# A change to a kernel

A Trainium2 kernel in raw Bass. Each change is traced through the code before it is run; then its result is given, and at the end why.

## The inputs

From the reference program:

~~~python
D_MODEL = 1024
BATCH = 1
SEQ = 512
DEPTH = 2
PLE_DIM = 256
N_A = DEPTH // 2
N_B = DEPTH - N_A
SB_HEAD_DIM = 64
SB_HEADS = D_MODEL // SB_HEAD_DIM
SB_WIDTH = SB_HEADS * SB_HEAD_DIM
DIFF_QK_DIM = 64
DIFF_V_DIM = 2 * DIFF_QK_DIM
DIFF_HEADS = D_MODEL // DIFF_V_DIM
DIFF_QK_WIDTH = DIFF_HEADS * DIFF_QK_DIM
DIFF_WIDTH = DIFF_HEADS * DIFF_V_DIM
N_BUCKETS = 32
MAX_DISTANCE = 128
BLOCK_Q = 128
EPS = 1e-6
NEG_INF = -1e30
kernel_name = "yoco_stickbreak_diffattn_hybrid"
_drawn_inputs = setup_inputs
def setup_inputs(seed: int = 0) -> dict:
    key = jax.random.key(seed)
    ks = jax.random.split(key, 18)
    def nrm(k, shape, scale):
        return jax.random.normal(k, shape, jnp.float32) * scale
    def gain(k, shape):
        return 1.0 + 0.02 * jax.random.normal(k, shape, jnp.float32)
    fan = D_MODEL ** -0.5
    return {
        "x": nrm(ks[0], (BATCH, SEQ, D_MODEL), 1.0),
        "p": nrm(ks[1], (DEPTH, BATCH, SEQ, PLE_DIM), 1.0),
        "attn_norm": gain(ks[2], (DEPTH, D_MODEL)),
        "w_in_a": nrm(ks[3], (N_A, D_MODEL, 4 * SB_WIDTH), fan),
        "w_out_a": nrm(ks[4], (N_A, SB_WIDTH, D_MODEL), SB_WIDTH ** -0.5),
        "kv_norm": gain(ks[5], (D_MODEL,)),
        "w_kv": nrm(ks[6], (D_MODEL, 2 * DIFF_QK_WIDTH + DIFF_WIDTH), fan),
        "w_q_b": nrm(ks[7], (N_B, D_MODEL, 2 * DIFF_QK_WIDTH + DIFF_WIDTH), fan),
        "diff_lambda": nrm(ks[8], (N_B, 4, DIFF_QK_DIM), 0.1),
        "diff_subln": gain(ks[9], (N_B, DIFF_V_DIM)),
        "w_out_b": nrm(ks[10], (N_B, DIFF_WIDTH, D_MODEL), DIFF_WIDTH ** -0.5),
        "rel_bias": nrm(ks[11], (N_BUCKETS, DIFF_HEADS), 0.5),
        "ple_norm": gain(ks[12], (DEPTH, D_MODEL)),
        "w_ple_proj": nrm(ks[13], (DEPTH, PLE_DIM, D_MODEL), PLE_DIM ** -0.5),
        "w_ple_gate": nrm(ks[14], (DEPTH, D_MODEL, D_MODEL), fan),
        "final_norm": gain(ks[15], (D_MODEL,)),
    }
def setup_inputs(seed=0):
    import zlib
    import numpy as np
    out = dict(_drawn_inputs(seed))
    spreads = {}
    factors = {'attn_norm': 3.943,
     'kv_norm': 6.016,
     'diff_subln': 25.184,
     'ple_norm': 41.932,
     'final_norm': 8.164}
    for name, (base, spread) in spreads.items():
        noise = np.random.default_rng([zlib.crc32(name.encode()), seed]).standard_normal(out[name].shape)
        drawn = base * np.exp(spread * noise) if base else spread * noise
        out[name] = __import__('jax').numpy.asarray(drawn.astype(out[name].dtype))
    for name, factor in factors.items():
        out[name] = (out[name] * factor).astype(out[name].dtype)
    return out
~~~

## The kernel

This version passes the check below. Parts that the changes do not touch are left out, as marked.

~~~python
from contextlib import ExitStack
import math
import numpy as np
import concourse.bass as bass
from concourse import mybir
F32 = mybir.dt.float32
F32R = mybir.dt.float32r
ALU = mybir.AluOpType
ACT = mybir.ActivationFunctionType
AX = mybir.AxisListType
D = 1024
S = 512
NT = D // 128
DP = 256
HEADS_A = 16
HEADS_B = 8
# ... lines 17 to 20 left out
UNIT = 1024
U_G, U_V, U_Q, U_O, U_P, U_T, U_LAYER = 0, 8, 16, 32, 40, 44, 52
R_G, R_Q, R_O, R_P, R_T, R_LAYER = 0, 8, 24, 32, 40, 48
# ... lines 24 to 27 left out
NGA = 3 * HEADS_A
NSB = 4 * HEADS_B
def build(nc, xT, pT, w_units, gains, subln, lamp, table, onehot, scratch, outT):
    with ExitStack() as ctx:
        def sb(name, shape, dt=F32, where=ctx):
            return where.enter_context(nc.sbuf_tensor(name, shape, dt))
        def sem(name):
            return ctx.enter_context(nc.semaphore(name))
        bank = [ctx.enter_context(nc.psum_tensor(f"bank{i}", [128, 512], F32)) for i in range(8)]
        h = sb("h", [128, NT * S])
        ph = [sb(f"split{i}_hi", [128, NT * S], F32R) for i in range(2)]
        pl = [sb(f"split{i}_lo", [128, NT * S], F32R) for i in range(2)]
        gp = sb("gp", [128, NT * S])
# ... lines 41 to 48 stand in the diff
        sq = sb("sq", [128, S])
        tmp = sb("tmp", [128, 2, S])
        ones = sb("ones", [128, 128])
        trif = sb("trif", [128, 128])
        gn = sb("gains_sb", [128, 6 * NT])
        sub = sb("subln_sb", [128, 1])
        lp = tmp[:, 0, 0:256].rearrange("p (a d) -> p a d", a=4)
        lpp = tmp[:, 1, 0:128].rearrange("p (a d) -> p a d", a=2)
        lam = sb("lam", [128, 4])
        tb = sb("table_sb", [NB + 1, HEADS_B])
# ... lines 59 to 64 stand in the diff
            asp = sb("sp", [128, 2, S], F32, tA)
            aw = sb("w_att", [128, 2, S], F32, tA)
            alh = sb("l_hi", [128, 4, S], F32R, tA)
            all_ = sb("l_lo", [128, 4, S], F32R, tA)
            awh = sb("wa_hi", [128, 2, S], F32R, tA)
# ... lines 70 to 82 stand in the diff
        brow = [gp[:, 2048:2048 + BW], gp[:, 3072:3072 + BW]]
        s_x = [sem(f"s_x{i}") for i in range(4)]
        s_cst = sem("s_cst")
        s_lp = sem("s_lp")
# ... lines 87 to 95 left out
        s_unit = sem("s_unit")
# ... lines 97 to 126 left out
        s_vp = sem("s_vp")
        s_og = sem("s_og")
        s_oh = sem("s_oh")
        s_ol = sem("s_ol")
# ... lines 131 to 144 left out
        s_bt = [sem(f"s_bt{i}") for i in range(2)]
        s_s = sem("s_s")
        s_ttr = sem("s_ttr")
        s_nm = sem("s_nm")
# ... lines 149 to 152 left out
        s_pr = sem("s_pr")
        s_tr = sem("s_tr")
        s_pth = sem("s_pth")
        s_pte = sem("s_pte")
        s_pv = sem("s_pv")
# ... lines 158 to 164 left out
        def X(which, k, part=slice(0, S)):
# ... lines 166 to 170 left out
        def repeat(eng, unrolled, n, body):
            if unrolled:
                for it in range(n):
                    body(it)
            else:
                with eng.Fori(0, n) as it:
                    body(it)
# ... lines 178 to 200 left out
        def _(pe):
            def mm3(out, lh, ll, rh, rl, start, stop, last=None):
                pe.matmul(out, lhsT=lh, rhs=rh, start=start, stop=False, skip_group_check=True)
                pe.matmul(out, lhsT=lh, rhs=rl, start=False, stop=False, skip_group_check=True)
                return pe.matmul(out, lhsT=ll, rhs=rh, start=False, stop=stop, skip_group_check=True)
            def product(slot, which, k, start, stop):
                c = slice(128 * k, 128 * k + 128)
                return mm3(bank[slot % 2][:, :], wh[:, slot, c], wl[:, slot, c],
                           X(ph[which], k), X(pl[which], k), start, stop)
            def open_unit(u, slot, r):
                pe.wait_ge(s_wl, u + 1)
                if not isinstance(r, int) or r >= 2:
                    pe.wait_ge(s_read, r - 1)
            def unit(u, slot, which, r, ready=None):
                open_unit(u, slot, r)
                for k in range(NT):
                    if ready is not None:
                        pe.wait_ge(ready[0], ready[1] + k + 1)
                    last = product(slot, which, k, k == 0, k == NT - 1)
                last.then_inc(s_unit, 1)
            def stat(v):
                pe.wait_ge(s_ss, 9 * (v + 1))
                pe.matmul(bank[6][:, :], lhsT=ones[:, :], rhs=ssq[:, :], start=True, stop=True)
                for i in range(4):
                    last = pe.matmul(bank[7][:, i:i + 1], lhsT=ssq[:, 128 * i:128 * i + 128],
                                     rhs=ones[:, 0:1], start=(i == 0), stop=True, skip_group_check=True)
                last.then_inc(s_stat, 1)
            def values(L):
                with pe.Fori(0, 2) as half:
                    pe.wait_ge(s_vl, half * 4 + (8 * L + 1))
                    for j in range(4):
                        pe.wait_ge(s_wl, half * 4 + (L * U_LAYER + U_V + j + 1))
                        for i in range(4):
                            rows = slice(128 * i, 128 * i + 128)
                            for kk in range(2):
                                k = 2 * j + kk
                                c = slice(512 * kk, 512 * kk + 512)
                                last = mm3(bank[2 + i][:, :], X(ph[0], k, rows), X(pl[0], k, rows),
# ... lines 239 to 242 left out
            def scores_a(a, am, P):
# ... lines 244 to 252 left out
                for n, (i, off) in enumerate(GROUPS[g]):
# ... lines 254 to 256 left out
                    last = mm3(o, kh[rows, par, kc], kl[rows, par, kc], qh[rows, par, qc], ql[rows, par, qc],
                               n == 0, True)
                last.then_inc(s_z, 1)
            def logsums(a, am):
# ... lines 261 to 263 left out
                for i, off in GROUPS[g]:
                    for j in range(i, 4):
# ... lines 266 to 271 left out
                        for part in (alh, all_):
                            last = pe.matmul(o, lhsT=st[:, :], rhs=part[:, slot, src:src + w], start=False,
                                             stop=True, skip_group_check=True)
                last.then_inc(s_tri, 1)
            def heads_a(a, am, P):
# ... lines 277 to 280 left out
                if g == 0:
                    if hd == 0:
                        pe.wait_ge(s_vp, P * 2)
                    pe.wait_ge(s_og, P * 2 + (hd - 2))
                for i, off in GROUPS[g]:
                    w = S - 128 * i
                    last = mm3(o[:, 128 * i:S], vph[:, par, i, :], vpl[:, par, i, :],
                               awh[:, am % 2, off:off + w], awl[:, am % 2, off:off + w], i == 3, True)
                last.then_inc(s_av, 1)
            def block_a(P, Pm, dense, attend):
                a0 = P * 6 - 6 if isinstance(P, int) else P * 6 + (-6)
                u0 = P * 2 + U_Q
                for l in range(6):
# ... lines 294 to 297 left out
                    if dense and l < 4:
                        c = l // 2
                        slot = (2 * Pm + c) % 4
                        if l % 2 == 0:
                            open_unit(u0 + c, slot, P * 2 + (R_Q + c))
                        for k in range(4 * (l % 2), 4 * (l % 2) + 4):
# ... lines 304 to 321 stand in the diff
                if hd >= 2:
                    pe.wait_ge(s_bst, 2 * hd - 2)
                pe.matmul(bank[b][:, :], lhsT=ones[0:NB + 1, :], rhs=toh[:, 0:512], start=True, stop=True)
                pe.matmul(bank[b + 1][:, 0:BW - 512], lhsT=ones[0:NB + 1, :], rhs=toh[:, 512:BW],
                          start=True, stop=True).then_inc(s_brow, 1)
            def scores_b(a, P):
                hd, i = a // 4, a % 4
                if a % 8 == 0:
                    pe.wait_ge(s_qk, 2 * HEADS_A // 2 + 4 * P)
                rows = slice(64 * (hd % 2), 64 * (hd % 2) + 64)
# ... lines 332 to 334 left out
                for side in range(2):
                    kh, kl = bqk[side]
                    qh, ql = bqk[2 + side]
                    if a >= 1:
                        pe.wait_ge(s_ttr, 2 * a - 1 + side)
                    mm3(bank[2 + side][:, 0:w], qh[rows, par, qc], ql[rows, par, qc],
                        kh[rows, par, 0:w], kl[rows, par, 0:w], True, True).then_inc(s_s, 1)
            PT = [(4, 0, 0), (5, 0, 512), (6, 0, 1024), (5, 384, 896)]
            def transposes(a):
                hd, i = a // 4, a % 4
                pe.wait_ge(s_pr, a + 1)
                if i == 0 and hd > 0:
                    pe.wait_ge(s_pte, 3 * hd)
                for j in range(i + 1):
                    if j == 2 and i == 2 and hd > 0:
# ... lines 350 to 366 stand in the diff
                pe.wait_ge(s_osq, hd + 1)
                pe.matmul(bank[6][:, :], lhsT=ones[:, :], rhs=sq[:, :], start=True, stop=True).then_inc(s_nst, 1)
            def block_b(P):
                for l in range(8):
# ... lines 371 to 376 stand in the diff
                            if k == 0:
                                open_unit(U_LAYER + U_Q + 4 * P + c, c, R_LAYER + R_Q + 4 * P + c)
                            last = product(c, 0, k, k == 0, k == NT - 1)
                            if k == NT - 1:
                                last.then_inc(s_unit, 1)
                    tail_b(a)
            def tail_b(a):
                if 2 <= a < NSB + 2:
# ... lines 385 to 389 left out
            def gate_project(L):
                v = 2 * L
                for n in range(NT):
                    unit(L * U_LAYER + U_G + n, n % 4, 0, L * R_LAYER + R_G + n,
                         (s_xl, 8 * v) if n == 0 else None)
                    if n == 0:
# ... lines 396 to 402 stand in the diff
                    pe.wait_ge(s_wl, base + U_P + n + 1)
                    for nn in range(2):
                        pe.wait_ge(s_read, L * R_LAYER + R_P + 2 * n + nn - 1)
                        for kk in range(2):
                            c = slice(128 * (2 * nn + kk), 128 * (2 * nn + kk) + 128)
                            last = mm3(bank[nn][:, :], wh[:, n, c], wl[:, n, c], fh[:, kk, :], fl[:, kk, :],
                                       kk == 0, kk == 1)
                        last.then_inc(s_ple if nn == 0 else s_unit, 1)
                stat(2 * L + 1)
                tiles(L, U_T, R_T, 1, (s_xl, 8 * (2 * L + 1)))
# ... lines 413 to 416 left out
            block_a(1, 1, True, True)
            with pe.Fori(1, 4) as it:
                block_a(it * 2, 0, True, True)
# ... lines 420 to 425 stand in the diff
            rest(0)
            gate_project(1)
            values(1)
            pe.wait_ge(s_idn, 2)
# ... lines 430 to 435 stand in the diff
        @block.scalar
        def _(act):
            def split_hi(u, slot, gain):
                if gain:
                    act.wait_ge(s_wg, u + (1 - U_LAYER))
                elif isinstance(u, int):
                    act.wait_ge(s_wd[slot % 2], 16 * (u // 2) + 16)
                act.wait_ge(s_unit, u - 3) if not isinstance(u, int) or u > 3 else None
                act.activation(wh[:, slot, :], wf[:, slot % 2, :], ACT.Copy).then_inc(s_wh, 1)
            def split_hi_loop(it, c, step, slot):
                act.wait_ge(s_wd[slot % 2], it * (8 * step) + (16 * (c // 2) + 16))
                act.wait_ge(s_unit, it * step + (c - 3))
                act.activation(wh[:, slot, :], wf[:, slot % 2, :], ACT.Copy).then_inc(s_wh, 1)
# ... lines 449 to 451 left out
            def norm(v):
                act.preload_act_table_set("natural_log_exp_and_others")
                act.wait_ge(s_stat, v + 1)
                act.activation(rms[:, :], bank[6][:, :], ACT.Ln, scale=1.0 / D, bias=EPS).then_inc(s_lnr, 1)
                act.activation(rmc[:, :], bank[7][:, 0:4], ACT.Ln, scale=1.0 / D, bias=EPS).then_inc(s_lnr, 1)
                act.wait_ge(s_lnr, 2 * v + 2)
                act.activation(rms[:, :], rms[:, :], ACT.Exp, scale=-0.5).then_inc(s_rms, 1)
                act.activation(rmc[:, :], rmc[:, :], ACT.Exp, scale=-0.5).then_inc(s_rms, 1)
            def gate_project(L):
                for n in range(NT):
                    u = L * U_LAYER + U_G + n
                    split_hi(u + 2, (u + 2) % 4, gained(u + 2))
                    if n == 0:
                        norm(2 * L)
                        if L == 0:
                            act.wait_ge(s_lam, 3)
                            act.activation(lam[:, 0:2], lam[:, 0:2], ACT.Exp).then_inc(s_lame, 1)
                        act.preload_act_table(ACT.Silu)
                    act.wait_ge(s_read, L * R_LAYER + R_G + n + 1)
                    if L == 1 and n == 0:
                        act.wait_ge(s_hg, NT)
                    act.activation(tile(gp, n), tmp[:, n % 2, :], ACT.Silu).then_inc(s_silu, 1)
            def values(L):
                act.wait_ge(s_rms, 4 * L + 2)
                for half in range(2):
                    for j in range(4):
                        c = L * U_LAYER + U_V + j + 2
                        slot = (j + 2) % 4
                        if L == 1:
                            act.wait_ge(s_wg, half * 4 + (c + 1 - U_LAYER))
                            act.wait_ge(s_unit, half * 4 + (c - 3))
# ... lines 483 to 485 left out
                    for i in range(4):
                        if i < 3:
                            act.wait_ge(s_vres, half * 3 + (6 * L + i + 1))
                        else:
                            act.wait_ge(s_unit, half * 4 + (L * U_LAYER + U_V + 4))
# ... lines 491 to 494 left out
            def slot_a(a, am, P, Pm, l, dense, attend):
                qh, ql, kh, kl = aqk
                last = isinstance(a, int) and a >= NGA
# ... lines 498 to 504 left out
                if attend and not last:
                    w = GCOLS[am % 3]
                    buf = asp[:, am % 2, 0:w]
# ... lines 508 to 510 left out
                    act.activation(buf, bank[2 + am % 4][:, 0:w], ACT.Abs).then_inc(s_abs, 1)
                if dense and l in (0, 2):
# ... lines 513 to 516 left out
                    else:
                        it, b = P_it[0]
                        split_hi_loop(it, c + 2 * b, 4, slot)
                if attend and not last:
                    act.wait_ge(s_abs, a + 1)
                    act.activation(buf, buf, ACT.Exp, scale=-1.0).then_inc(s_ex, 1)
                if dense and l in (2, 4):
                    which = l // 2 - 1
                    act.wait_ge(s_read, P * 2 + (R_Q + which + 1))
                    if not (isinstance(P, int) and P < 2):
                        act.wait_ge(s_z, P * 6 - 6)
                    act.activation((qh, kh)[which][:, Pm, :], tmp[:, which, :], ACT.Copy,
                                   scale=(0.125, 1.0)[which]).then_inc(s_qh, 1)
                if attend and not last:
                    act.wait_ge(s_ex, a + 1)
                    act.activation(buf, buf, ACT.Ln, bias=1.0).then_inc(s_ln, 1)
                if attend and not (isinstance(a, int) and (a < 2 or a > NGA + 1)):
# ... lines 534 to 538 left out
                    act.activation(aw[:, b % 2, 0:w], bank[2 + b % 4][:, 0:w], ACT.Exp).then_inc(s_we, 1)
            P_it = [None]
            def block_a(P, Pm, dense, attend):
                for l in range(6):
                    slot_a(P * 6 + (l - 6), (Pm * 6 + l - 6) % 12, P, Pm, l, dense, attend)
            def split_heads(L, p, done):
                act.wait_ge(s_unit, L * U_LAYER + U_O)
                act.wait_ge(s_og, done)
                act.activation(X(ph[0], p), tile(gp, p), ACT.Copy).then_inc(s_oh, 1)
            def out_project(L):
                v = 2 * L + 1
# ... lines 550 to 556 stand in the diff
                            act.activation(toh, oh, ACT.Copy, scale=tb[:, k:k + 1]).then_inc(s_toh, 1)
                        act.wait_ge(s_read, it * 4 + (L * R_LAYER + R_O + j + 1))
                        stream_hi(v, k, gcol(3 + L, k))
                        square(v, k, tile(h, k))
                        if L == 0:
                            act.wait_ge(s_bst, 2 * k + 2)
                            act.dma_start(scratch[k], brow[k % 2]).then_inc(s_bout[k % 2], 16)
                for it in range(2):
                    body(it)
            def embed(L):
                act.wait_ge(s_p, 16 * (L + 1))
                act.activation(psplit[L][0][:, :, :], pstage[L][:, :, :], ACT.Copy).then_inc(s_pfh, 1)
            def embed_gate(L):
# ... lines 570 to 575 left out
                for n in range(NT):
# ... lines 577 to 579 left out
                    act.wait_ge(s_read, L * R_LAYER + R_T + n + 1)
# ... lines 581 to 585 left out
            def slot_b(a):
                if a % 4 == 0 and 0 <= a < NSB:
                    hd = a // 4 + 1
                    if 2 <= hd < HEADS_B:
                        act.wait_ge(s_ttr, 8 * (hd - 1))
                        load_bias(hd)
                if 0 <= a < NSB:
                    i = a % 4
# ... lines 594 to 602 stand in the diff
                    act.wait_ge(s_tr, 4 * hd + 4)
                    if hd > 0:
                        act.wait_ge(s_pv, hd)
                    for b, c, w in ((4, 0, 512), (5, 512, 512), (6, 1024, 256)):
                        act.activation(pth[:, c:c + w], bank[b][:, 0:w], ACT.Copy).then_inc(s_pth, 1)
                if a >= 7 and (a - 7) % 4 == 0:
                    hd = (a - 7) // 4
                    act.wait_ge(s_pv, hd + 1)
# ... lines 611 to 616 stand in the diff
                    act.activation(ssq[:, :], bank[6][:, :], ACT.Ln, scale=1.0 / 128, bias=EPS)\
                       .then_inc(s_nln, 1)
                    act.wait_ge(s_nln, hd + 1)
                    act.activation(ssq[:, :], ssq[:, :], ACT.Exp, scale=-0.5).then_inc(s_nrm, 1)
            def load_bias(hd):
                src = scratch[hd].rearrange("p n -> (p n)")[127:127 + 128 * (BW - 1)]
                act.dma_start(bt[:, hd % 2, :], src.rearrange("(p n) -> p n", n=BW - 1)[:, 0:S])\
                   .then_inc(s_bt[hd % 2], 16)
            def dense_b(P, l):
                if P < 4:
# ... lines 627 to 630 left out
                    if l in (2, 3, 5, 6):
                        c = (2, 3, 5, 6).index(l)
                        act.wait_ge(s_read, R_LAYER + R_Q + 4 * P + c + 1)
                        if P >= 2:
                            act.wait_ge(s_s, 16 * (P - 1))
# ... lines 636 to 645 left out
            split_hi(1, 1, False)
# ... lines 647 to 651 left out
            with act.Fori(1, 4) as it:
                P_it[0] = (it, 0)
                block_a(it * 2, 0, True, True)
                P_it[0] = (it, 1)
                block_a(it * 2 + 1, 1, True, True)
# ... lines 657 to 662 stand in the diff
            split_heads(0, 7, 17)
            act.wait_ge(s_ol, NT)
            act.dma_start(pstage[0][:, :, :], pT[0].rearrange("k p t -> p k t")).then_inc(s_p, 16)
# ... lines 666 to 677 left out
            load_bias(1)
            values(1)
            for P in range(5):
# ... lines 681 to 691 stand in the diff
            out_project(1)
            embed(1)
            embed_gate(1)
            norm(4)
        @block.vector
        def _(dve):
            def split_lo(u, slot):
                dve.wait_ge(s_wh, u + 1)
                dve.tensor_tensor(wl[:, slot, :], wf[:, slot % 2, :], wh[:, slot, :], ALU.subtract)\
                   .then_inc(s_wl, 1)
# ... lines 702 to 705 left out
            def stream_lo(v, k, gain):
# ... lines 707 to 710 left out
                else:
                    dve.scalar_tensor_tensor(out, src, gain, hi, ALU.mult, ALU.subtract).then_inc(s_xl, 1)
            def add_squares(v, k):
                dve.wait_ge(s_sq, k + (8 * v + 1))
                dve.wait_ge(s_ss, k + (9 * v + 1))
                dve.tensor_tensor(ssq[:, :], ssq[:, :], sq[:, :], ALU.add).then_inc(s_ss, 1)
            def scaled(u, r, slot, t):
                dve.wait_ge(s_unit, u + 1)
                dve.tensor_tensor(tmp[:, t, :], bank[slot % 2][:, :], rms[:, :], ALU.mult).then_inc(s_read, 1)
            def gate_project(L):
                for n in range(NT):
# ... lines 722 to 725 left out
                    if n >= 2:
                        dve.wait_ge(s_silu, NT * L + n - 1)
                    scaled(u, r, n, n % 2)
            def values(L):
                dve.wait_ge(s_silu, NT * (L + 1))
                with dve.Fori(0, 2) as half:
# ... lines 732 to 734 left out
                    for i in range(4):
                        dst = bass.ds(half * 512 + 1024 * i, 512)
                        dve.wait_ge(s_vh, half * 4 + (8 * L + i + 1))
                        dve.scalar_tensor_tensor(pl[1][:, dst], bank[2 + i][:, :], rmc[:, i:i + 1],
                                                 ph[1][:, dst], ALU.mult, ALU.subtract).then_inc(s_vl, 1)
            def slot_a(a, am, P, Pm, l, dense, attend):
# ... lines 741 to 752 left out
                if dense and l in (3, 5):
                    which = (l - 3) // 2
                    dst, hi = (ql, kl)[which], (qh, kh)[which]
                    dve.wait_ge(s_qh, P * 2 + (which + 1))
                    dve.scalar_tensor_tensor(dst[:, Pm, :], tmp[:, which, :], (0.125, 1.0)[which],
                                             hi[:, Pm, :], ALU.mult, ALU.subtract).then_inc(s_qk, 1)
                if dense and l in (2, 4):
                    which = l // 2 - 1
                    scaled(P * 2 + (U_Q + which), None, which, which)
                if attend and not (isinstance(a, int) and a >= NGA):
                    w = GCOLS[am % 3]
                    buf = asp[:, am % 2, 0:w]
# ... lines 765 to 777 left out
            def head_out(a, hd, P, l):
# ... lines 779 to 782 left out
                dve.tensor_tensor(t, bank[6 + hd][rows, :], t, ALU.mult).then_inc(s_og, 1)
            def block_a(P, Pm, dense, attend):
                for l in range(6):
                    slot_a(P * 6 + (l - 6), (Pm * 6 + l - 6) % 12, P, Pm, l, dense, attend)
            def split_heads(L, p):
                dve.wait_ge(s_oh, NT * L + p + 1)
                dve.tensor_tensor(X(pl[0], p), tile(gp, p), X(ph[0], p), ALU.subtract).then_inc(s_ol, 1)
            def out_project(L):
                v = 2 * L + 1
                def body(it):
# ... lines 793 to 799 stand in the diff
                        add_squares(v, k)
                        if L == 0:
                            b = 2 + 2 * (k % 2)
                            dve.wait_ge(s_brow, k + 1)
                            if k >= 2:
# ... lines 805 to 811 stand in the diff
                                  ALU.subtract).then_inc(s_pfl, 1)
                if L == 0:
                    for i in range(2):
                        dve.wait_ge(s_bout[i], 16 * (HEADS_B // 2))
                for n in range(4):
                    u = L * U_LAYER + U_P + n
                    split_lo(u + 2, (u + 2) % 4)
                    for nn in range(2):
                        dve.wait_ge(s_ple if nn == 0 else s_unit, 4 * L + n + 1 if nn == 0 else u + 1)
                        dve.tensor_copy(tile(gp, 2 * n + nn), bank[nn][:, :]).then_inc(s_read, 1)
# ... lines 822 to 824 left out
                for n in range(NT):
# ... lines 826 to 830 left out
                    dve.wait_ge(s_sig, NT * L + n + 1)
                    dve.tensor_tensor(t, t, tile(gp, n), ALU.mult).then_inc(s_gm, 1)
                    dve.wait_ge(s_gm, NT * L + n + 1)
                    dve.tensor_tensor(tile(h, n), tile(h, n), t, ALU.add).then_inc(s_hg, 1)
# ... lines 835 to 837 left out
            def combine(a):
                i = a % 4
                w, c = 128 * i + 128, 8 * (a % 2)
                dve.wait_ge(s_e, 2 * a + 2)
                dve.reciprocal(small[:, c + 6:c + 8], small[:, c + 4:c + 6]).then_inc(s_rc, 1)
# ... lines 843 to 855 stand in the diff
                    hd = (a - 6) // 4
                    for n, (b, c, w) in enumerate(((4, 0, 512), (5, 512, 512), (6, 1024, 256))):
# ... lines 858 to 884 stand in the diff
                        u = U_LAYER + U_Q + 4 * P + (0, 2, 3, 5).index(l) + 2
                        split_lo(u, u % 4)
                    if l in (3, 4, 6, 7):
                        c = (3, 4, 6, 7).index(l)
                        dve.wait_ge(s_qh, 2 * (HEADS_A // 2) + 4 * P + c + 1)
                        dve.scalar_tensor_tensor(bqk[c][1][:, P % 2, :], tmp[:, c % 2, :], (1.0, 0.125)[c // 2],
                                                 bqk[c][0][:, P % 2, :], ALU.mult, ALU.subtract)\
                           .then_inc(s_qk, 1)
                    if l in (2, 3, 5, 6):
                        c = (2, 3, 5, 6).index(l)
                        scaled(U_LAYER + U_Q + 4 * P + c, None, c, c % 2)
            dve.memset(tb[NB:NB + 1, :], NEG).then_inc(s_tb0, 1)
            dve.wait_ge(s_trf, 2)
            dve.tensor_scalar(neg1[:, :], ones[:, :], -1.0, None, ALU.mult).then_inc(s_one, 1)
            dve.tensor_copy(tri[:, :], trif[:, :]).then_inc(s_one, 1)
            dve.memset(small[:, 0:8], 0.0).then_inc(s_vl, 1)
            dve.memset(small[:, 8:16], 0.0).then_inc(s_og, 1)
            clear(0)
            dve.wait_ge(s_lp, 32)
            dve.tensor_tensor(lpp, lp[:, 0:4:2, :], lp[:, 1:4:2, :], ALU.mult).then_inc(s_lam, 1)
            dve.wait_ge(s_lam, 1)
            dve.tensor_reduce(lam[:, 0:2], lpp, AX.X, ALU.add).then_inc(s_lam, 1)
            dve.tensor_scalar(sub[:, :], sub[:, :], 1.0 - LAM_INIT, None, ALU.mult).then_inc(s_lam, 1)
            dve.wait_ge(s_cst, 16)
            split_lo(0, 0)
            for k in range(NT):
                stream_lo(0, k, gcol(0, k))
                add_squares(0, k)
            split_lo(1, 1)
# ... lines 914 to 917 left out
            with dve.Fori(1, 4) as it:
                block_a(it * 2, 0, True, True)
                block_a(it * 2 + 1, 1, True, True)
# ... lines 921 to 926 stand in the diff
            split_heads(0, 7)
            clear(1)
            out_project(0)
# ... lines 930 to 933 left out
            dve.wait_ge(s_lam, 4)
            dve.tensor_scalar(lam[:, 3:4], lam[:, 2:3], -LAM_INIT, None, ALU.add).then_inc(s_lam, 1)
            values(1)
# ... lines 937 to 949 stand in the diff
            embed_gate(1)
            dve.wait_ge(s_rms, 10)
            for k in range(NT):
                dve.scalar_tensor_tensor(tile(h, k), tile(h, k), gcol(5, k), rms[:, :], ALU.mult, ALU.mult)\
                   .then_inc(s_fin, 1)
        @block.gpsimd
        def _(pool):
            pool.memset(ones[:, :], 1.0).then_inc(s_trf, 1)
            pool.memset(trif[:, :], -1.0).then_inc(s_t0, 1)
            pool.wait_ge(s_t0, 1)
            pool.affine_select(out=trif[:, :], in_=trif[:, :], compare_op=ALU.is_ge, fill=0.0, base=0,
                               pattern=[[-1, 128]], channel_multiplier=1).then_inc(s_trf, 1)
            pool.wait_ge(s_one, 2)
            pool.memset(trif[:, :], 0.0).then_inc(s_idn, 1)
# ... lines 964 to 966 left out
            def value_columns(n, slot):
                for src, dst in ((ph[1], vph), (pl[1], vpl)):
                    view = src[:, :].rearrange("p (i c) -> p i c", i=4)
                    pool.tensor_copy(dst[:, slot, :, :], view[:, :, bass.ds(n * 128, 128)]).then_inc(s_vp, 1)
# ... lines 971 to 974 left out
            def slot_a(a, am, P, Pm, l, copy):
# ... lines 976 to 983 left out
                if not (isinstance(a, int) and a >= NGA):
                    pool.wait_ge(s_sp, a + 1)
                    t, n = diagonal(asp[:, am % 2, :], am % 3)
                    pool.tensor_tensor(t, t, past[:, 0:n, :], ALU.mult).then_inc(s_ml, 1)
# ... lines 988 to 1002 left out
            with pool.Fori(1, 4) as it:
                block_a(it * 2, 0)
                block_a(it * 2 + 1, 1)
            block_a(8, 0, False)
            for a in range(NGA, NGA + 2):
                slot_a(a, a % 12, 9, 1, 1, False)
            def gain(u, g, per):
                k0 = 0 if per == 128 else 2 * (u % 4)
                t = wf[:, u % 2, :].rearrange("p (k c) -> p k c", c=per)
                n = UNIT // per
                pool.wait_ge(s_wd[u % 2], 16 * (u // 2) + 16)
# ... lines 1014 to 1020 stand in the diff
                gain(U_LAYER + U_G + n, 2, 128)
            for n in range(U_Q - U_V):
                gain(U_LAYER + U_V + n, 1, 512)
                if n < 4:
                    for m in range(2 * n, 2 * n + 2):
                        pool.wait_ge(s_silu, NT + m + 1)
                        if m == 0:
                            pool.wait_ge(s_lam, 3)
                        pool.tensor_scalar(tile(gp, m), tile(gp, m), sub[:, 0:1], None, ALU.mult).then_inc(s_silc, 1)
            q_units = [(U_LAYER + U_Q + n, 1 if n % 4 < 2 else 2) for n in range(16)]
# ... lines 1031 to 1050 stand in the diff
    n = np.maximum(dist, 0)
    nf = np.maximum(n, 1).astype(np.float32)
    half = NB // 2
    large = half + (np.log(nf / half) / np.float32(math.log(128 / half)) * (NB - half)).astype(np.int32)
# ... lines 1055 to 1100 left out
~~~

## The check

Each version is built for the chip and then run in the instruction-level simulator with its race detector on. The run must end, and the outputs must be finite and agree with the reference within bounds. A version can fail by a data race, a semaphore race, a deadlock, NaN or inf, wrong values, a read of memory that it has not written, or a refusal by the build. The simulator fills memory that was never written with NaN and refuses most reads of bytes that still belong to an earlier tile.

## Change 1, to the kernel above

~~~diff
--- before.py
+++ after.py
@@ -41,8 +41,6 @@
         wf = sb("w_f32", [128, 2, UNIT])
         wh = sb("w_hi", [128, 4, UNIT], F32R)
         wl = sb("w_lo", [128, 4, UNIT], F32R)
-        vph = sb("v_cols_hi", [128, 2, 4, 128], F32R)
-        vpl = sb("v_cols_lo", [128, 2, 4, 128], F32R)
         rms = sb("rms", [128, S])
         rmc = sb("rms_col", [128, 4])
         ssq = sb("ssq", [128, S])
@@ -59,6 +57,8 @@
         small = sb("small", [128, 16])
         tA, tB = ExitStack(), ExitStack()
         with tA:
+            vph = sb("v_cols_hi", [128, 2, 4, 128], F32R, tA)
+            vpl = sb("v_cols_lo", [128, 2, 4, 128], F32R, tA)
             neg1 = sb("neg1", [128, 128], F32R, tA)
             past = sb("past", [128, 2, 128], F32, tA)
             tri = sb("tri", [128, 128], F32R, tA)
@@ -70,13 +70,13 @@
             awl = sb("wa_lo", [128, 2, S], F32R, tA)
             aqk = [sb(n, [128, 2, S], F32R, tA) for n in ("a_qh", "a_ql", "a_kh", "a_kl")]
         with tB:
-            e1 = sb("e1", [128, 2, S], F32, tB)
-            e2 = sb("e2", [128, S], F32, tB)
+            e1 = sb("e1", [128, 4, S], F32, tB)
+            e2 = sb("e2", [128, 2, S], F32, tB)
             bt = sb("bias_tile", [128, 2, S], F32, tB)
             pth = sb("pt_hi", [128, 1280], F32R, tB)
             ptl = sb("pt_lo", [128, 1280], F32R, tB)
             bqk = [[sb(f"b_{n}{q}", [128, 2, S], F32R, tB) for q in "hl"] for n in ("k1", "k2", "q1", "q2")]
-        pstage = [asp, e1]
+        pstage = [asp, e2]
         psplit = [(aqk[0], aqk[1]), (bqk[0][0], bqk[0][1])]
         oh = gp[0:NB + 1, 0:BW]
         toh = gp[0:NB + 1, 1024:1024 + BW]
@@ -304,18 +304,23 @@
                             last = product(slot, 0, k, k == 0, k == NT - 1)
                         if l % 2:
                             last.then_inc(s_unit, 1)
+                    if not dense and l > 0:
+                        out_early(0, l - 1)
                     if attend and not (isinstance(a, int) and a < 2):
                         logsums(a - 2, (am - 2) % 12)
                     if attend and not (isinstance(a, int) and a < 3):
                         heads_a(a - 3, (am - 3) % 12, P if l >= 3 else P - 1)
-            def tiles(L, U, R, which, ready, after=None):
-                def body(it):
+            def tiles(L, U, R, which, ready):
+                with pe.Fori(0, 2) as it:
                     for j in range(4):
                         unit(it * 4 + (L * U_LAYER + U + j), j, which, it * 4 + (L * R_LAYER + R + j),
                              ready if j == 0 else None)
-                        if after:
-                            after(it * 4 + j)
-                repeat(pe, after is not None, 2, body)
+            def out_early(L, k):
+                for c in range(2):
+                    if k == 0:
+                        open_unit(L * U_LAYER + U_O + c, c, L * R_LAYER + R_O + c)
+                    pe.wait_ge(s_ol, NT * L + k + 1)
+                    product(c, 0, k, k == 0, False)
             def bias_row(hd):
                 b = 2 + 2 * (hd % 2)
                 pe.wait_ge(s_toh, hd + 1)
@@ -350,17 +355,17 @@
                         pe.wait_ge(s_nln, hd)
                     b, c, _ = PT[j]
                     c += 128 * (i - j)
-                    last = pe.transpose(bank[b][:, c:c + 128], e1[:, a % 2, 128 * j:128 * j + 128], trif[:, :])
+                    last = pe.transpose(bank[b][:, c:c + 128], e1[:, a % 4, 128 * j:128 * j + 128], trif[:, :])
                 last.then_inc(s_tr, 1)
             def head_b(hd):
                 pe.wait_ge(s_pte, 3 * hd + 3)
-                pe.wait_ge(s_vp, 2 * (HEADS_A // 2) + 2 * (hd + 1))
                 if hd > 0:
                     pe.wait_ge(s_on, hd)
                 for j in range(4):
                     w = S - 128 * j
                     _, _, c = PT[j]
-                    last = mm3(bank[7][:, 128 * j:S], vph[:, hd % 2, j, :], vpl[:, hd % 2, j, :],
+                    v = slice(UNIT * j + 128 * hd, UNIT * j + 128 * hd + 128)
+                    last = mm3(bank[7][:, 128 * j:S], ph[1][:, v], pl[1][:, v],
                                pth[:, c:c + w], ptl[:, c:c + w], j == 0, True)
                 last.then_inc(s_pv, 1)
             def head_stat(hd):
@@ -371,6 +376,8 @@
                     a = 8 * P + l - 8
                     if 0 <= a < NSB:
                         scores_b(a, P)
+                    if P == 4 and 1 <= l < 6:
+                        out_early(1, l - 1)
                     if P < 4 and l < 6:
                         for m in range(16 * l // 3, 16 * (l + 1) // 3):
                             c, k = m // 8, m % 8
@@ -396,7 +403,16 @@
                         stat(v)
             def rest(L):
                 base = L * U_LAYER
-                tiles(L, U_O, R_O, 0, (s_ol, NT * L), bias_row if L == 0 else None)
+                for n in range(NT):
+                    if n < 2:
+                        for k in range(6, NT):
+                            pe.wait_ge(s_ol, NT * L + k + 1)
+                            last = product(n, 0, k, False, k == NT - 1)
+                        last.then_inc(s_unit, 1)
+                    else:
+                        unit(base + U_O + n, n % 4, 0, L * R_LAYER + R_O + n)
+                    if L == 0:
+                        bias_row(n)
                 pe.wait_ge(s_pfl, L + 1)
                 fh, fl = psplit[L]
                 for n in range(4):
@@ -420,6 +436,8 @@
                 block_a(it * 2 + 1, 1, True, True)
             block_a(8, 0, False, True)
             for a in range(NGA, NGA + 3):
+                if a == NGA + 1:
+                    out_early(0, 5)
                 if a < NGA + 2:
                     logsums(a - 2, (a - 2) % 12)
                 heads_a(a - 3, (a - 3) % 12, 8)
@@ -430,6 +448,8 @@
             for P in range(5):
                 block_b(P)
             for a in range(NSB, NSB + 4):
+                if a == NSB + 1:
+                    out_early(1, 5)
                 tail_b(a)
             rest(1)
             stat(4)
@@ -550,7 +570,8 @@
                 def body(it):
                     for j in range(4):
                         k = it * 4 + j
-                        split_hi_loop(it, L * U_LAYER + U_O + j + 2, 4, (j + 2) % 4)
+                        if k >= 2:
+                            split_hi(L * U_LAYER + U_O + k + 2, (k + 2) % 4, False)
                         if L == 0:
                             if k > 0:
                                 act.wait_ge(s_brow, k)
@@ -594,9 +615,9 @@
                     w = 128 * i + 128
                     act.wait_ge(s_nm, a + 1)
                     c = 8 * (a % 2)
-                    act.activation(e1[:, a % 2, 0:w], e1[:, a % 2, 0:w], ACT.Exp, bias=small[:, c + 2:c + 3],
+                    act.activation(e1[:, a % 4, 0:w], e1[:, a % 4, 0:w], ACT.Exp, bias=small[:, c + 2:c + 3],
                                    accum_out=small[:, c + 4:c + 5]).then_inc(s_e, 1)
-                    act.activation(e2[:, 0:w], e2[:, 0:w], ACT.Exp, bias=small[:, c + 3:c + 4],
+                    act.activation(e2[:, a % 2, 0:w], e2[:, a % 2, 0:w], ACT.Exp, bias=small[:, c + 3:c + 4],
                                    accum_out=small[:, c + 5:c + 6]).then_inc(s_e, 1)
                 if a >= 5 and (a - 5) % 4 == 0 and (a - 5) // 4 < HEADS_B:
                     hd = (a - 5) // 4
@@ -611,6 +632,8 @@
                     if hd > 0:
                         act.wait_ge(s_nst, hd)
                     act.activation(sq[:, :], bank[7][:, :], ACT.Square).then_inc(s_osq, 1)
+                if a >= 8 and a % 4 == 0:
+                    hd = (a - 8) // 4
                     act.wait_ge(s_nst, hd + 1)
                     if hd > 0:
                         act.wait_ge(s_og, HEADS_A + 1 + hd)
@@ -657,6 +680,8 @@
             for l in range(6):
                 slot_a(42 + l, (42 + l) % 12, 8, 0, l, False, True)
                 split_heads(0, l, 2 * l + 3)
+                if l in (2, 4):
+                    split_hi(U_O + 1 + l // 2, 1 + l // 2, False)
             for a in range(NGA, NGA + 2):
                 slot_a(a, a % 12, 9, 1, 0, False, True)
             split_heads(0, 6, 15)
@@ -681,11 +706,16 @@
                 for l in range(8):
                     slot_b(8 * P + l - 8)
                     dense_b(P, l)
-                    if P == 4 and l < 6:
+                    if P == 4 and l < 5:
                         split_heads(1, l, HEADS_A + l + 2)
-            for a in range(NSB, NSB + 4):
+                    if P == 4 and l in (5, 6):
+                        split_hi(U_LAYER + U_O + l - 3, l - 3, False)
+                    if P == 4 and l == 7:
+                        split_heads(1, 5, HEADS_A + 7)
+            for a in range(NSB, NSB + 5):
                 slot_b(a)
-            split_heads(1, 6, HEADS_A + 8)
+                if a == NSB + 3:
+                    split_heads(1, 6, HEADS_A + 8)
             split_heads(1, 7, HEADS_A + 9)
             act.wait_ge(s_ol, 2 * NT)
             act.dma_start(pstage[1][:, :, :], pT[1].rearrange("k p t -> p k t")).then_inc(s_p, 16)
@@ -793,7 +823,8 @@
                     for j in range(4):
                         c = L * U_LAYER + U_O + j
                         k = it * 4 + j
-                        split_lo(it * 4 + (c + 2), (j + 2) % 4)
+                        if k >= 2:
+                            split_lo(it * 4 + (c + 2), (j + 2) % 4)
                         dve.wait_ge(s_unit, it * 4 + (c + 1))
                         dve.tensor_tensor(tile(h, k), tile(h, k), bank[j % 2][:, :], ALU.add).then_inc(s_read, 1)
                         stream_lo(v, k, gcol(3 + L, k))
@@ -805,7 +836,8 @@
                                 dve.wait_ge(s_bout[k % 2], 16 * (k // 2))
                             dve.tensor_copy(brow[k % 2][:, 0:512], bank[b][:, :]).then_inc(s_bst, 1)
                             dve.tensor_copy(brow[k % 2][:, 512:BW], bank[b + 1][:, 0:BW - 512]).then_inc(s_bst, 1)
-                repeat(dve, L == 0, 2, body)
+                for it in range(2):
+                    body(it)
             def embed_gate(L):
                 dve.wait_ge(s_pfh, L + 1)
                 dve.tensor_tensor(psplit[L][1][:, :, :], pstage[L][:, :, :], psplit[L][0][:, :, :],
@@ -843,13 +875,30 @@
                 dve.wait_ge(s_rc, a + 1)
                 dve.tensor_scalar(small[:, c + 7:c + 8], small[:, c + 7:c + 8], lam[:, 3:4], None, ALU.mult)\
                    .then_inc(s_nr, 1)
-                dve.tensor_scalar(e1[:, a % 2, 0:w], e1[:, a % 2, 0:w], small[:, c + 6:c + 7], None, ALU.mult)\
+                dve.tensor_scalar(e1[:, a % 4, 0:w], e1[:, a % 4, 0:w], small[:, c + 6:c + 7], None, ALU.mult)\
                    .then_inc(s_e1n, 1)
                 dve.wait_ge(s_nr, a + 1)
                 dve.wait_ge(s_e1n, a + 1)
-                dve.scalar_tensor_tensor(e1[:, a % 2, 0:w], e2[:, 0:w], small[:, c + 7:c + 8],
-                                         e1[:, a % 2, 0:w], ALU.mult, ALU.add).then_inc(s_pr, 1)
-            def slot_b(a, P, l):
+                dve.scalar_tensor_tensor(e1[:, a % 4, 0:w], e2[:, a % 2, 0:w], small[:, c + 7:c + 8],
+                                         e1[:, a % 4, 0:w], ALU.mult, ALU.add).then_inc(s_pr, 1)
+            def slot_b(a):
+                if 0 <= a < NSB:
+                    hd, i = a // 4, a % 4
+                    w, c = 128 * i + 128, 8 * (a % 2)
+                    if i == 0:
+                        dve.wait_ge(s_bt[hd % 2], 16 * (hd // 2) + 16)
+                    if a >= 4:
+                        dve.wait_ge(s_tr, a - 3)
+                    if a >= 2:
+                        dve.wait_ge(s_pr, a - 1)
+                    for side, buf in enumerate((e1[:, a % 4, 0:w], e2[:, a % 2, 0:w])):
+                        dve.wait_ge(s_s, 2 * a + side + 1)
+                        dve.tensor_tensor_reduce(buf, bank[2 + side][:, 0:w], bt[:, hd % 2, S - w:S], 1.0, -3e38,
+                                                 ALU.add, ALU.max, small[:, c + side:c + side + 1])\
+                           .then_inc(s_ttr, 1)
+                    dve.wait_ge(s_ttr, 2 * a + 2)
+                    dve.tensor_scalar(small[:, c + 2:c + 4], small[:, c:c + 2], -1.0, None, ALU.mult)\
+                       .then_inc(s_nm, 1)
                 if 1 <= a < NSB + 1:
                     combine(a - 1)
                 if a >= 6 and (a - 6) % 4 == 0 and (a - 6) // 4 < HEADS_B:
@@ -858,27 +907,10 @@
                         dve.wait_ge(s_pth, 3 * hd + n + 1)
                         dve.tensor_tensor(ptl[:, c:c + w], bank[b][:, 0:w], pth[:, c:c + w], ALU.subtract)\
                            .then_inc(s_pte, 1)
-                if a >= 8 and a % 4 == 0:
-                    hd = (a - 8) // 4
+                if a >= 9 and (a - 9) % 4 == 0:
+                    hd = (a - 9) // 4
                     dve.wait_ge(s_nrm, hd + 1)
                     dve.tensor_tensor(ssq[:, :], bank[7][:, :], ssq[:, :], ALU.mult).then_inc(s_on, 1)
-                if 0 <= a < NSB:
-                    hd, i = a // 4, a % 4
-                    w, c = 128 * i + 128, 8 * (a % 2)
-                    if i == 0:
-                        dve.wait_ge(s_bt[hd % 2], 16 * (hd // 2) + 16)
-                    if a >= 2:
-                        dve.wait_ge(s_tr, a - 1)
-                    if a >= 1:
-                        dve.wait_ge(s_pr, a)
-                    for side, buf in enumerate((e1[:, a % 2, 0:w], e2[:, 0:w])):
-                        dve.wait_ge(s_s, 2 * a + side + 1)
-                        dve.tensor_tensor_reduce(buf, bank[2 + side][:, 0:w], bt[:, hd % 2, S - w:S], 1.0, -3e38,
-                                                 ALU.add, ALU.max, small[:, c + side:c + side + 1])\
-                           .then_inc(s_ttr, 1)
-                    dve.wait_ge(s_ttr, 2 * a + 2)
-                    dve.tensor_scalar(small[:, c + 2:c + 4], small[:, c:c + 2], -1.0, None, ALU.mult)\
-                       .then_inc(s_nm, 1)
             def dense_b(P, l):
                 if P < 4:
                     if l in (0, 2, 3, 5):
@@ -921,6 +953,8 @@
             for l in range(6):
                 slot_a(42 + l, (42 + l) % 12, 8, 0, l, False, True)
                 split_heads(0, l)
+                if l in (2, 4):
+                    split_lo(U_O + 1 + l // 2, 1 + l // 2)
             for a in range(NGA, NGA + 4):
                 slot_a(a, a % 12, 9, 1, a - NGA, False, True)
             split_heads(0, 6)
@@ -937,13 +971,18 @@
             dve.wait_ge(s_lam, 5)
             for P in range(5):
                 for l in range(8):
-                    slot_b(8 * P + l - 8, P, l)
+                    slot_b(8 * P + l - 8)
                     dense_b(P, l)
-                    if P == 4 and l < 6:
+                    if P == 4 and l < 5:
                         split_heads(1, l)
-            for a in range(NSB, NSB + 5):
-                slot_b(a, 5, a - NSB)
-            split_heads(1, 6)
+                    if P == 4 and l in (5, 6):
+                        split_lo(U_LAYER + U_O + l - 3, l - 3)
+                    if P == 4 and l == 7:
+                        split_heads(1, 5)
+            for a in range(NSB, NSB + 6):
+                slot_b(a)
+                if a == NSB + 3:
+                    split_heads(1, 6)
             split_heads(1, 7)
             clear(3)
             out_project(1)
@@ -1014,7 +1053,7 @@
                 col = gn[:, g * NT + k0:g * NT + k0 + n].rearrange("p (k o) -> p k o", o=1).to_broadcast([128, n, per])
                 pool.tensor_tensor(t, t, col, ALU.mult).then_inc(s_wg, 1)
             def gate_head(a):
-                hd = (a - 8) // 4
+                hd = (a - 9) // 4
                 pool.wait_ge(s_on, hd + 1)
                 pool.tensor_tensor(tile(gp, hd), ssq[:, :], tile(gp, hd), ALU.mult).then_inc(s_og, 1)
             for n in range(U_V):
@@ -1031,20 +1070,15 @@
             for n in range(2):
                 gain(*q_units.pop(0), 128)
             pool.wait_ge(s_vl, 17)
-            for hd in range(2):
-                value_columns(hd, hd)
             for P in range(5):
                 for l in range(8):
                     a = 8 * P + l - 8
-                    if a >= 8 and a % 4 == 0:
-                        pool.wait_ge(s_pv, a // 4 - 1)
-                        value_columns(a // 4, (a // 4) % 2)
                     if P < 4 and l in (0, 2, 3, 5) and q_units:
                         gain(*q_units.pop(0), 128)
-                    if a >= 8 and a % 4 == 0:
+                    if a >= 9 and a % 4 == 1:
                         gate_head(a)
-            for a in range(NSB, NSB + 5):
-                if a % 4 == 0:
+            for a in range(NSB, NSB + 6):
+                if a % 4 == 1:
                     gate_head(a)
 def bucket_rows():
     dist = 511 - np.arange(BW)
~~~

### Trace

1. Hunks in order.
- vph, vpl move from the outer stack into tA.
- e1 grows to 4 slots, e2 to 2; pstage[1] becomes e2.
- PE `block_a` gains `out_early(0, l-1)`; `tiles` loses `after`; `out_early` is new (banks 0, 1; s_ol, s_wl, s_read).
- transposes use e1[a % 4]; `head_b` reads ph[1]/pl[1] and drops its s_vp wait.
- `block_b` gains `out_early(1, l-1)`; `rest` finishes units 0 and 1 with k = 6, 7; `out_early(L, 5)` enters both tails.
- ACT: O units 2 and 3 are split earlier, exps use the new slots, norm work moves from slot 4hd+7 to 4hd+8, and tails lengthen.
- DVE: scores come before combine, s_on moves to 4hd+9, and the same early splits appear.
- Pool: no layer-B value columns; gate_head at 4hd+9.

2. Space. Outside the stacks 8192 B leave. tB was 4096+2048+4096+5120+5120+32768 = 53248 B and becomes 59392 B. tA was 512+1024+512+4096+4096+8192+8192+4096+4096+16384 = 51200 B and becomes 59392 B. The peak falls from 8192+53248 = 61440 to 59392. Space closes.

3. Overlay, if allocation follows declaration. tA: vph/vpl 0..8191, neg1/past/tri to 10239, asp 10240..14335, aw ..18431, alh ..26623, all_ ..34815, awh/awl ..43007, aqk from 43008. tB: e1 0..8191, e2 8192..12287, bt 12288..16383, pth from 16384, bqk 26624..59391. Does bt[0] (12288..14335) hit asp, which is pstage[0]? Yes. It is harmful only if `load_bias(0)` runs before `embed_gate(0)` is past its pstage read. That call lies in left-out lines 666 to 677. The neighbouring `load_bias(1)` stands right before `values(1)`, after layer 0's end. Nothing printed shows a fault. e1 and e2 are first written in layer-B slots, after vph, neg1 and tri are dead. psplit[0] (aqk[0], aqk[1]) lies under q1, written only in layer-B dense work, after `rest(0)`.

4. `out_early(0, ·)`: banks and weights. `open_unit(32, 0, 24)` waits s_wl 33 and s_read 23; c = 1 waits 34 and 24. Gate gives 8 reads and Q gives 16, total 24, and the 23rd is the last read of bank 0. Units 32 and 33 are split by the dense prefetch, two ahead. Layer-A scores use banks 2..5 and outputs 6, 7, so nothing else writes 0 or 1. k = 0 starts each bank, and k = 1..5 then 6, 7 use start False, so has_written stays set, as the Trainium skill's PSUM page describes. s_unit is incremented once per unit, in `rest`.

5. Can PE wait for ever in block 8? At l it needs s_ol l, from DVE `split_heads(0, l-1)` at the end of slot l-1. ACT there waits s_unit 32 and s_og 2l+1. For l = 5 that is 11: the memset plus heads 0..9, long finished. k = 5 at a = 49 needs 13, heads 0..11. ACT's slot a-1 uses log sums of a-3, issued by PE in slot a-1. No cycle shows.

6. Early splits. l = 2 gives unit 34 slot 2, l = 4 gives unit 35 slot 3. ACT waits s_unit 31 and 32, so units 30 and 31, the last users of those slots, are done. DVE waits s_wh 35, 36. In `out_project` k = 0, 1 are skipped on both engines, and k = 2 gives unit 36 slot 0 with s_unit 33; k = 7 gives 41. Layer 1: l = 5, 6 give 86 and 87 with slots 2, 3, s_unit 83 and 84. Counts agree.

7. `rest(0)`. n = 0 finishes unit 32, then `bias_row(0)` waits s_toh 1, which ACT gives at k = 0 without needing a split. n = 2 waits s_read 25, the DVE read of bank 0. Unit 36 at n = 4 needs ACT at k = 2, which needs s_read 26 from n = 1. The chain moves forward.

8. DVE `slot_b(a)`. e1[a % 4] was last read by transposes(a-4), and s_tr a-3 is its count. e2[a % 2] and `small` columns 8*(a%2) were last used by combine(a-2); s_pr a-1 is its count. First trips: a = 2 waits s_pr 1; a = 4 waits s_tr 1. Last: a = 31 waits s_tr 28 and s_pr 30. combine(31) in slot 32 writes columns 14, 15, whose readers in combine(29) are covered by that s_pr 30. ACT's accumulators for a follow s_nm a+1, hence after the wait. These close.

9. Slot order. transposes(a-2) in PE slot a (ACT's s_tr wait at 4hd+5 fits) needs s_pr a-1, produced in DVE slot a-1. DVE slot a now first needs scores_b(a), issued before tail_b(a). ACT exp(a) needs s_nm a+1, which follows ttr(a) and stands before combine(a-1). No loop.

10. Bank 6 and the delayed Ln. transposes(4hd+2) in PE slot 4hd+4 waits s_nln hd, which ACT now gives in slot 4hd+4. Is that a cycle? ACT first needs s_nm of that slot, from scores issued before the tail; then s_nst hd, which must come by slot 4hd+3 because PE's final tail ends at 35 = 7+28; then s_og for the earlier head from slot 4hd+1. All precede, so it closes. The exact tail lines 385 to 389 are left out.

11. Bank 7, ssq, sq. DVE multiplies at 4hd+9 after s_nrm, after ACT's Square. `head_b(hd)` waits s_on hd, from slot 4hd+5, and s_pte from 4hd+6. ACT's next Ln waits s_og 17+hd, so the pool's ssq read is over. ACT's Square waits s_nst hd before sq is rewritten. Tail ranges: ACT reaches 36 = 8+28, DVE and pool reach 37 = 9+28, and pool handles heads 6 and 7 at 33 and 37.

12. `head_b` operands. values writes 1024*i + 512*half; v = 1024*j + 128*hd names the same columns the copy used. Who orders the writes before PE, with the s_vp wait gone? Pool waits s_vl 17 = 1+8+8, then issues gains (s_wg) for later Q units; ACT (s_wh), DVE (s_wl) and PE's `open_unit` follow in block P = 0. head_b(0) comes after them. ph[1] is covered because DVE waits s_vh before each s_vl. ph[1] is rewritten by out_project(1) only after split_heads(1, 7), whose s_og 25 lies behind every s_pv.

13. `out_early(1, ·)`. At PE slot 24+l it needs k = l-1 ready in slot 23+l. For k = 4, gate_head(4) is at slot 25, while the split is at 28. k = 5: gate at 29, split at 31, use at 33. Banks 0, 1 wait s_read 71 and 72. ph[0] is rewritten only after s_unit 84. split_heads(1, 6) after slot 35 needs gate at 33. No cycle.

14. pstage[1] = e2 keeps shape [128, 2, 512]; its DMA waits s_ol 16, after DVE's combine(31). This closes.

15. Weighing. No fault is certain or shown. The riskiest new access is `head_b` reading pl[1] without its own wait, closed by `pool.wait_ge(s_vl, 17)` through the later gains to s_wl. The residual risk is bt[0] over pstage[0] in unprinted lines. The forecast is a pass.

Verdict before the run: it passes the check (chance of passing: 82 in 100).

### Result

The version passed the check.

## Why change 1 passed

A near version deadlocked:

~~~text
DeadlockException: Deadlock detected!
simulate(): machine quiescent with 11 timeline(s) still parked — deadlock:
  Core 0: PE waits for DVE, DVE waits for PL, PL waits for ACT, ACT waits for PE.
  The program has branches, so an instruction said to be still to come may never run.
  Core 0: PE is stuck at I-1038 (Matmult, kernel.py:203): s_ol (Sem150) is 0 and must be >= 1. DVE I-5158 (TensorTensor, kernel.py:815) would add 1, but comes 3 instructions after I-5153, where DVE is stuck; 15 more instructions would add to it.
[cut]
~~~

From that version to this one:

~~~diff
--- before.py
+++ after.py
@@ -305,6 +305,6 @@
                         if l % 2:
                             last.then_inc(s_unit, 1)
-                    if not dense:
-                        out_early(0, l)
+                    if not dense and l > 0:
+                        out_early(0, l - 1)
                     if attend and not (isinstance(a, int) and a < 2):
                         logsums(a - 2, (am - 2) % 12)
@@ -377,6 +377,6 @@
                     if 0 <= a < NSB:
                         scores_b(a, P)
-                    if P == 4 and l < 6:
-                        out_early(1, l)
+                    if P == 4 and 1 <= l < 6:
+                        out_early(1, l - 1)
                     if P < 4 and l < 6:
                         for m in range(16 * l // 3, 16 * (l + 1) // 3):
@@ -437,4 +437,6 @@
             block_a(8, 0, False, True)
             for a in range(NGA, NGA + 3):
+                if a == NGA + 1:
+                    out_early(0, 5)
                 if a < NGA + 2:
                     logsums(a - 2, (a - 2) % 12)
@@ -447,4 +449,6 @@
                 block_b(P)
             for a in range(NSB, NSB + 4):
+                if a == NSB + 1:
+                    out_early(1, 5)
                 tail_b(a)
             rest(1)
~~~

The easiest place to break is PE's wait on `s_ol` inside block 8 of layer A. PE runs its stream in order, and in each slot `out_early` stands before `logsums(a - 2, ...)`, so any engine that needs those log sums sits behind the wait.

In the near version `out_early(0, l)` at l = 0 (a = 42) waits for `s_ol` 1. DVE gives it only in `split_heads(0, 0)`, after its own `slot_a(42, ...)`. The message shows PE at `s_ol` 0, DVE stuck 3 instructions before the add, and the chain DVE, PL, ACT, PE. ACT's wait is likely for `logsums(40, ...)`, which feeds its `ACT.Exp` from `bank[2 + b % 4]`; that wait line is left out.

Here `if not dense and l > 0: out_early(0, l - 1)` first waits for `s_ol` 1 at a = 43, when PE has already issued `logsums(40, ...)` and `heads_a(39, ...)`, so DVE can finish slot 42. At l = 5 it waits for `s_ol` 5, from slot 46. The sixth part moves to `if a == NGA + 1: out_early(0, 5)`, before `rest(0)` continues with k = 6. The deciding rule comes from the code and the message: an in-order engine must not wait for a result that depends on its own later instructions.

On a chip. No chip run of this version is shown, and a pass in the simulator leaves that open.

The trace in hindsight. The forecast was right. Step 5 decided it: it asked whether PE can wait for ever in block 8, found the supplier at the end of the previous slot, and noted that PE has by then issued the log sums ACT needs there. The near run confirms that one slot less closes a cycle. Step 5 leaned on left-out wait lines in the layer-A `slot_a`. Step 3 left the `load_bias(0)` call open in left-out lines, and step 10 the exact tail lines; this run of the passing version shows no race or deadlock from either. Step 15 named `head_b` as the riskiest access, while the near run broke at the `s_ol` wait.

To carry over. When work is moved earlier on an in-order engine behind a semaphore wait, find the slot in which the supplier increments it, and check that the supplier needs nothing, directly or through other engines, that the waiting engine issues after that wait.
